# A change to a kernel

A Trainium2 kernel in Tile. Each change is traced through the code before it is run; then its result is given, and at the end why.

## The inputs

From the reference program:

~~~python
D_MODEL = 1024
BATCH = 1
SEQ = 1024
DEPTH = 2
N_MIXERS = 2
N_LRU_LAYERS = (DEPTH + N_MIXERS - 1) // N_MIXERS
N_RWKV_LAYERS = DEPTH // N_MIXERS
D_RNN = 1280
LRU_BLOCKS = 10
LRU_BLOCK = D_RNN // LRU_BLOCKS
CONV_WIDTH = 4
LRU_C = 8.0
LRU_MIN_RAD = 0.9
LRU_MAX_RAD = 0.999
RW_HEAD = 64
RW_HEADS = D_MODEL // RW_HEAD
LORA_DECAY = 64
LORA_AAA = 64
LORA_MV = 32
LORA_GATE = 160
N_SHIFT_MIX = 6
RW_GN_EPS = 64e-5
D_FF = ((8 * D_MODEL // 3 + 255) // 256) * 256
D_PLE = 256
RMS_EPS = 1e-6
_first_inputs = first_inputs
_narrow_inputs = first_inputs
DEPTH_2 = 1
D_MIX = D_MODEL
D_SSM = D_MIX // 2
D_ATTN = D_MIX // 2
SSM_GROUP_CH = 16
SSM_GROUPS = D_SSM // SSM_GROUP_CH
SSM_STATE = 64
HEAD_DIM = 64
N_HEADS = D_ATTN // HEAD_DIM
KV_HEADS = 2
Q_PER_KV = N_HEADS // KV_HEADS
WINDOW = 128
BLOCK = 128
EPS = 1e-6
SPLIT_SIZES = (D_SSM, D_SSM, N_HEADS * HEAD_DIM, KV_HEADS * HEAD_DIM, KV_HEADS * HEAD_DIM, D_ATTN)
D_IN = sum(SPLIT_SIZES)
def setup_inputs(seed=0):
    out = dict(first_inputs(seed))
    for name, value in second_inputs(seed + 1).items():
        if name != "x":
            out[name + "_2"] = value
    return out
def setup_inputs(seed=0):
    import zlib
    import numpy as np
    out = dict(_drawn_inputs(seed))
    spreads = {}
    factors = {'ssm_b_glu_2': 8.0, 'attn_sinks_2': 3.68, 'pl_b_gate_2': 8.0}
    for name, (base, spread) in spreads.items():
        noise = np.random.default_rng([zlib.crc32(name.encode()), seed]).standard_normal(out[name].shape)
        drawn = base * np.exp(spread * noise) if base else spread * noise
        out[name] = jnp.asarray(drawn.astype(out[name].dtype))
    for name, factor in factors.items():
        out[name] = (out[name] * factor).astype(out[name].dtype)
    return out
~~~

## The kernel

This version passes the check below. Parts that the changes do not touch are left out, as marked.

~~~python
from collections import deque
from contextlib import ExitStack
import concourse.bass as bass
import concourse.tile as tile
from concourse import mybir
from concourse.masks import make_identity
F32 = mybir.dt.float32
F32R = mybir.dt.float32r
I32 = mybir.dt.int32
AF = mybir.ActivationFunctionType
ALU = mybir.AluOpType
ADD, SUB, MUL, MAX = ALU.add, ALU.subtract, ALU.mult, ALU.max
T = 1024
D = 1024
KD = 8
HALF = 512
# ... lines 17 to 21 left out
class Weights:
    def __init__(self, nc, ctx, tc, bufs=3, raw=2):
# ... lines 24 to 37 left out
        for s0, s1, src in parts:
# ... lines 39 to 41 left out
    def _split(self, i):
# ... lines 43 to 47 left out
        self.nc.scalar.copy(out=hi[s], in_=t[s])
# ... lines 49 to 54 left out
        self.ready.append((self.view(hi, kp, nk, m), self.view(lo, kp, nk, m)))
# ... lines 56 to 58 left out
    @staticmethod
# ... lines 60 to 78 left out
class Kernel:
# ... lines 80 to 82 left out
    def vec_list(self):
        i = self.i
        L = []
        def add(name, ap, rows):
            L.append((name, ap, rows))
# ... lines 88 to 121 left out
    def load_vecs(self, pool):
# ... lines 123 to 125 left out
        for name, ap, rows in L:
            if n + rows > 128 or name in ("lru_b_in", "norm_ffn"):
                chunks.append((cur, n))
                cur, n = [], 0
            cur.append((name, ap, rows, n))
            n += rows
        chunks.append((cur, n))
# ... lines 133 to 149 left out
    def t512(self, tag, bufs=2, dt=F32, n=HALF, pool=None):
# ... lines 151 to 155 left out
    def mm3(self, ps, w, x, nk, kofs=0, start=True, stop=True, kp=128, m=128):
        hi, lo = w
        for k in range(nk):
            xh, xl = x(k)
            a, b = hi[0:kp, kofs + k, 0:m], lo[0:kp, kofs + k, 0:m]
            mm = self.nc.tensor.matmul
            mm(ps, a, xh, start=start and k == 0, stop=False)
            mm(ps, a, xl, start=False, stop=False)
            mm(ps, b, xh, start=False, stop=stop and k == nk - 1)
    def split(self, hi, lo, src):
        self.nc.scalar.copy(out=hi, in_=src)
        self.nc.vector.tensor_tensor(out=lo, in0=src, in1=f32(hi), op=SUB)
    def split3(self, out, src, q):
        self.nc.scalar.copy(out=out[0:96, :], in_=src[0:96, :])
        r = slice(32 * q, 32 * q + 32)
        self.nc.vector.tensor_tensor(out=out[r, :], in0=src[r, :], in1=f32(out[r, :]), op=SUB)
    def norm_begin(self, pool, gain):
        if not isinstance(pool, dict):
# ... lines 174 to 176 left out
    def norm_add(self, s, k, half, h=None):
        self.norm_split(s, k, half, h)
        self.norm_sq(s, k, half)
    def norm_split(self, s, k, half, h=None):
# ... lines 181 to 191 left out
        if half not in s["acc"]:
# ... lines 193 to 207 left out
        s["rstd"][half] = r
    def norm_done(self, s, half):
        self.deferred.append(lambda: self.norm_rstd(s, half))
    def xof(self, s, half):
# ... lines 212 to 217 stand in the diff
        h = self.h[m, half]
        self.nc.vector.tensor_tensor(out=h, in0=ps, in1=h, op=ADD)
    def load_x(self, yp):
        nc = self.nc
# ... lines 222 to 224 left out
        for half in range(2):
# ... lines 226 to 237 left out
        for half in range(2):
# ... lines 239 to 269 left out
        tt = nc.vector.tensor_tensor
        v10 = lambda n, o=0: self.vecs[:, self.vcol[n] + o:self.vcol[n] + o + 10]
        self.cb = pool.tile([128, 10], F32, name="convb")
        tt(out=self.cb, in0=v10("lru_conv_w"), in1=v10("lru_conv_w", 10), op=ADD)
        for q in (20, 30):
            tt(out=self.cb, in0=self.cb, in1=v10("lru_conv_w", q), op=ADD)
        tt(out=self.cb, in0=self.cb, in1=v10("lru_b_in", 10), op=MUL)
        tt(out=self.cb, in0=self.cb, in1=v10("lru_conv_b"), op=ADD)
# ... lines 278 to 295 left out
    def hawk(self, yp):
        def ht(tag, bufs=2, dt=F32, n=HALF):
# ... lines 298 to 300 left out
        tt, act = nc.vector.tensor_tensor, nc.scalar.activation
# ... lines 302 to 320 left out
        def rec_conv(j, half):
# ... lines 322 to 332 left out
            st[j, half].update(X=X, xs=(xh, xl))
        def gate(j, half, w):
# ... lines 335 to 337 left out
            G = ht("hG", 2)
            tt(out=G, in0=p, in1=n0["rstd"][half], op=MUL)
            act(out=G, in_=G, func=AF.Gelu_apprx_tanh, bias=self.v("lru_b_in", j))
            st[j, half]["G"] = G
# ... lines 342 to 381 left out
            nc.gpsimd.tensor_tensor(out=I, in0=I, in1=s["G"], op=MUL)
# ... lines 383 to 461 left out
    @staticmethod
# ... lines 463 to 477 left out
        tt = nc.vector.tensor_tensor
# ... lines 479 to 513 left out
    def load_p(self, r, src, pool, halves=(0, 1)):
        nc = self.nc
        for half in halves:
            t = pool.tile([128, 4, 256], F32, tag="pin", name="pin", bufs=1)
            nc.scalar.dma_start(out=t, in_=src[half * 512:(half + 1) * 512, :].rearrange("(t p) c -> p t c", p=128))
            yield
            for k in range(2):
# ... lines 521 to 525 left out
                nc.scalar.copy(out=hi, in_=p)
                nc.vector.tensor_tensor(out=lo, in0=p, in1=f32(hi), op=SUB)
                r[k, half] = (hi, lo)
    def ple_weights(self, i, halves):
        wg = self.i["ple_w_gate"][i].rearrange("(k p) m -> p k m", p=128)
        wp = self.i["ple_w_proj"][i].rearrange("(k p) m -> p k m", p=128)
        for m in range(8):
            s = slice(m * 128, (m + 1) * 128)
            self.W.add(("pg", i, m, halves), [(0, 8, wg[:, :, s])], 128, 8, 128)
            self.W.add(("pp", i, m, halves), [(0, 2, wp[:, :, s])], 128, 2, 128)
    def ple(self, i, nin, pp, fin, halves, last=None, px=None):
        nc = self.nc
        tt = nc.vector.tensor_tensor
        if px is None:
            px = {}
            for _ in self.load_p(px, self.i["p"][i, 0], pp, halves):
                yield
        for m in range(8):
            w = self.W.get(("pg", i, m, halves))
            s = {}
            for half in halves:
# ... lines 547 to 549 left out
                t = self.t512("fg", 2, pool=pp)
# ... lines 551 to 557 left out
            w = self.W.get(("pp", i, m, halves))
# ... lines 559 to 569 left out
    def rw_setup(self):
# ... lines 571 to 577 left out
        self.arD = [d.tile([8, 128, 1024], F32, name=f"arD{h}") for h in range(2)]
        self.kbD = [d.tile([8, 128, 1024], F32, name=f"kbD{h}") for h in range(2)]
        self.vD = d.tile([8, 128, D], F32, name="vD")
        self.ntD = [d.tile([16, 8, 64, 64], F32, name=f"ntD{h}") for h in range(2)]
        self.ttD = [d.tile([2, 16, 8, 32, 32], F32, name=f"ttD{h}") for h in range(2)]
        self.t1D = [d.tile([16, 8, 32, 32], F32, name=f"t1D{h}") for h in range(2)]
        self.sgD = d.tile([160, T], F32, name="sgD")
        self.qD = d.tile([8, 128, T], F32, name="qD")
    def rw_consts(self, pool):
# ... lines 587 to 605 left out
        for par in range(2):
            r, a = (0, 1) if par == 0 else (1, 0)
            nc.gpsimd.tensor_copy(out=self.gmask[:, par, r * 64:(r + 1) * 64], in_=inc)
            nc.gpsimd.tensor_copy(out=self.gmask[:, par, a * 64:(a + 1) * 64], in_=st)
# ... lines 610 to 616 stand in the diff
        r = lambda ap: ap.rearrange("(k p) m -> p k m", p=128)
        wk, wr, wv = r(i["rw_w_rkv"][0, 1]), r(i["rw_w_rkv"][0, 0]), r(i["rw_w_rkv"][0, 2])
        sl = lambda j: slice(j * 128, (j + 1) * 128)
        for j in range(8):
# ... lines 621 to 625 left out
        for f in range(4):
            for q in range(2):
                W.add(("rv", half, f, q), [(0, 4, wv[:, 4 * q:4 * q + 4, f * 256:(f + 1) * 256])], 128, 4, 256)
# ... lines 629 to 631 left out
    def rw_shift(self, half, ap):
# ... lines 633 to 635 left out
        hs = slice(half * HALF, (half + 1) * HALF)
        xn, dx = self.xnd = [], []
        self.mixpool, self.nmix, self.mix2 = ap, 0, []
        for k in range(8):
            x = ap.tile([128, HALF + 1], F32, tag=f"xn{k}", name="xn")
            nc.sync.dma_start(out=x[:, 1:], in_=self.hD[k, :, hs])
# ... lines 642 to 650 left out
            xn.append(x)
            dx.append(d)
            yield
        for k in range(8):
            self.mix2.append(self.rw_mix(2, k, None))
# ... lines 656 to 665 left out
    def rw_proj(self, half, ap):
        nc = self.nc
        act = nc.scalar.activation
        hs = slice(half * HALF, (half + 1) * HALF)
        def at(tag, bufs=2, dt=F32, n=HALF):
# ... lines 671 to 675 left out
        for j in range(8):
# ... lines 677 to 679 left out
            nc.scalar.copy(out=t, in_=p)
            act(out=sq, in_=t, func=AF.Square, scale=self.v("rw_k_k", j))
            nc.tensor.matmul(pn[0:16, :], self.hsel[:, j, :], sq, start=j == 0, stop=j == 7)
            nc.sync.dma_start(out=self.kD[j, :, hs], in_=t)
# ... lines 684 to 688 left out
        nc.sync.dma_start(out=self.rnD[:, hs], in_=t[0:16, :])
        lo = at("lo", 1)
        def lora(name, c, r, f):
# ... lines 692 to 695 left out
            if f is None:
                nc.scalar.copy(out=lo[r, :], in_=p[0:64, :])
            else:
                act(out=lo[r, :], in_=p[0:64, :], func=f)
        lora("rw1", 1, slice(0, 64), AF.Tanh)
        yield
        x = mix(0)
        for j in range(8):
# ... lines 704 to 706 left out
            nc.scalar.copy(out=t, in_=p)
            nc.sync.dma_start(out=self.rD[j, :, hs], in_=t)
            yield
        lora("ra1", 4, slice(64, 128), None)
        nc.sync.dma_start(out=self.loD[:, hs], in_=lo)
        yield
        x = mix(3)
        for f in range(4):
            w = [self.W.get(("rv", half, f, 0)), self.W.get(("rv", half, f, 1))]
            for q in range(4):
                p = self.psum()
                for k in range(8):
                    wh, wl = w[k // 4][0][:, k % 4, :], w[k // 4][1][:, k % 4, :]
                    xh, xl = (t[:, q * 128:(q + 1) * 128] for t in x[k])
                    mm = nc.tensor.matmul
                    mm(p[:, 0:256], xh, wh, start=k == 0, stop=False)
                    mm(p[:, 0:256], xl, wh, start=False, stop=False)
                    mm(p[:, 0:256], xh, wl, start=False, stop=k == 7)
                vt = at("vt", 2, n=256)
                nc.scalar.copy(out=vt, in_=p[:, 0:256])
                nc.sync.dma_start(out=self.vD[half * 4 + q, :, f * 256:(f + 1) * 256], in_=vt)
                yield
        x = mix(5)
        for q, m in ((0, 128), (1, 32)):
# ... lines 731 to 735 left out
            nc.sync.dma_start(out=self.sgD[q * 128:q * 128 + m, hs], in_=t[0:m, :])
            yield
    def rw_elem(self, half, ap):
        nc = self.nc
        tt, ts, stt, act = (nc.vector.tensor_tensor, nc.vector.tensor_scalar,
                            nc.vector.scalar_tensor_tensor, nc.scalar.activation)
        gtt = nc.gpsimd.tensor_tensor
        hs = slice(half * HALF, (half + 1) * HALF)
        def at(tag, bufs=2, dt=F32, n=HALF):
            return self.t512(tag, bufs, dt, n, ap)
        halves = (slice(0, 64), slice(64, 128))
        X, W2 = (at("xw", 1, F32R), at("xa", 1, F32R)), (at("w2", 1, F32R, 1024), at("a2", 1, F32R, 1024))
        wl = at("w2l", 1, F32R, 1024)
        for e, n in ((0, "rw_w2"), (1, "rw_a2")):
            t = at("t_s", 1)
            for r in halves:
                nc.sync.dma_start(out=t[r, :], in_=self.loD[halves[e], hs])
            nc.scalar.copy(out=X[e], in_=t)
            r = halves[1 - e]
            tt(out=X[e][r, :], in0=t[r, :], in1=f32(X[e][r, :]), op=SUB)
            for q in range(2):
                t = at("t_s", 1)
                s = slice(q * 512, (q + 1) * 512)
                for r in halves:
                    nc.sync.dma_start(out=t[r, :], in_=self.i[n][0, :, s])
                nc.scalar.copy(out=W2[e][:, s], in_=t)
# ... lines 762 to 767 left out
        for j in range(8):
            kr, rr, nb = at("kr", 2), at("rr", 1), at("nb", 1)
            nc.sync.dma_start(out=kr, in_=self.kD[j, :, hs])
            nc.sync.dma_start(out=rr, in_=self.rD[j, :, hs])
            for e in range(2):
                nc.sync.dma_start(out=nb[e * 64:(e + 1) * 64, :],
                                  in_=self.rnD[2 * j + e:2 * j + e + 1, hs].to_broadcast([64, HALF]))
            pw, pa = self.psum("g"), self.psum("g")
            js = slice(j * 128, (j + 1) * 128)
# ... lines 777 to 781 left out
            AR = ap.tile([128, 4, 4, 64], F32, tag="AR", name="AR", bufs=2)
            KB = ap.tile([128, 4, 4, 64], F32, tag="KB", name="KB", bufs=2)
            R, K = AR[:, :, 0:4:3, :], KB[:, :, 0:4:3, :]
            A, B = AR[:, :, 1:3, :], KB[:, :, 1:3, :]
# ... lines 786 to 794 left out
            nc.vector.tensor_copy(out=self.dec[:, half, :, j:j + 1].rearrange("p (a b) c -> p a b c", b=2),
# ... lines 796 to 806 left out
            nc.sync.dma_start(out=self.arD[half][j], in_=AR.rearrange("p a b c -> p (a b c)"))
            nc.sync.dma_start(out=self.kbD[half][j], in_=KB.rearrange("p a b c -> p (a b c)"))
# ... lines 809 to 816 left out
            pe = [self.psum("zy0"), self.psum("zy1")]
            for ch in range(8):
                cp, par = ch // 2, ch % 2
                o = 64 if par == 0 else 0
                for e in range(2):
                    rows = slice(e * 64, e * 64 + 64)
                    nc.tensor.matmul(pe[e][o:o + 64, cp * 64:cp * 64 + 64], KB[rows, cp, 1 + par, :],
                                     AR[rows, cp, 1 + par, :], start=True, stop=True)
            for e in range(2):
                tt(out=nt[:, e * 256:(e + 1) * 256].rearrange("p (a b) -> p a b", b=64),
                   in0=pe[e][:, 0:256].rearrange("p (a b) -> p a b", b=64),
                   in1=self.mstrict.unsqueeze(1).to_broadcast([128, 4, 64]), op=MUL)
            for sd in range(2):
                par = 1 - sd
                dst = self.ntD[half][2 * j:2 * j + 2, par:8:2].rearrange("e c s t -> s (e c) t")
                nc.sync.dma_start(out=dst, in_=nt[sd * 64:(sd + 1) * 64, :].rearrange("p (a b) -> p a b", b=64))
# ... lines 833 to 840 left out
    def rw_lanes(self, half, b, ap):
# ... lines 842 to 845 left out
        src = self.ntD[half].rearrange("je c s t -> (je c) s t")
        for d in range(2):
            nc.sync.dma_start(out=N[d * 64:(d + 1) * 64],
                              in_=src[b * 64:(b + 1) * 64, d * 32:(d + 1) * 32, d * 32:(d + 1) * 32])
# ... lines 850 to 852 left out
        for s in range(31):
            r, c = 31 - s, s + 1
            p = P[:, 0:r * c].rearrange("p (t x) -> p t x", x=c)
            nc.vector.tensor_tensor(out=p, in0=N[:, s, s + 1:32].unsqueeze(2).to_broadcast([128, r, c]),
                                    in1=X[:, s:s + 1, 0:c].to_broadcast([128, r, c]), op=MUL)
# ... lines 858 to 865 left out
        nc.sync.dma_start(out=self.t1D[half].rearrange("je c t x -> (je c) (t x)")[b * 64:(b + 1) * 64],
                          in_=f2(X[0:64]))
        yield
    def rw_b(self, half, bp):
        nc = self.nc
        tt = nc.vector.tensor_tensor
        mm = nc.tensor.matmul
        self.lnw = bp.tile([128, D], F32, name="lnw")
        self.lnb = bp.tile([128, D], F32, name="lnb")
        for t, n in ((self.lnw, "rw_ln_w"), (self.lnb, "rw_ln_b")):
            nc.sync.dma_start(out=t, in_=self.i[n].to_broadcast([128, D]))
        st = {}
        def odd(t, e, a=0, n=16):
# ... lines 879 to 892 stand in the diff
        def load_cp(cp):
            s = st.setdefault(("cp", cp), {})
            V = bp.tile([128, D], F32, tag="V", name="V", bufs=2)
            nc.sync.dma_start(out=V, in_=self.vD[half * 4 + cp])
            TT = bp.tile([128, 16, 64], F32, tag="TT", name="TT", bufs=2)
            T1 = bp.tile([128, 16, 32], F32, tag="T1", name="T1", bufs=1)
            for sd in range(2):
                r = sd * 64
                nc.gpsimd.memset(TT[r + 32:r + 64, :, 0:32], 0.0)
                for e in range(2):
                    c, h = 2 * cp + (1 - sd + e) % 2, slice(e, 16, 2)
                    nc.sync.dma_start(out=TT[r:r + 32, h, 32:64],
                                      in_=self.ntD[half][h, c, 0:32, 32:64].rearrange("j s t -> s j t"))
                    for d in range(2):
                        nc.sync.dma_start(out=TT[r + 32 * d:r + 32 * d + 32, h, 32 * d:32 * d + 32],
                                          in_=self.ttD[half][d, h, c].rearrange("j x t -> x j t"))
                    nc.sync.dma_start(out=T1[r:r + 32, h], in_=self.t1D[half][h, c].rearrange("j t x -> t j x"))
            s.update(V=V, TT=TT, T1=T1)
# ... lines 911 to 930 stand in the diff
                r = slice(sd * 64, sd * 64 + 32)
                nc.scalar.copy(out=TT[r, :, 32:64], in_=p[r, :].rearrange("p (h t) -> p h t", t=32))
        def gram(c):
# ... lines 934 to 955 stand in the diff
        load(0)
        load_cp(0)
        load(1)
        gram(0)
        merge(0)
        kbt(0)
        yield
        Y = None
        for c in range(8):
            s = st[c]
            cp = c // 2
# ... lines 967 to 1013 stand in the diff
                if c % 2 == 1:
                    merge((c + 1) // 2)
# ... lines 1016 to 1028 stand in the diff
            if c < 6:
                load(c + 2)
            if c % 2 == 1:
                self.rw_gn(half, cp, Y, st["cp", cp]["V"], bp)
                yield
    @staticmethod
    def rv(c):
        return slice(0, 64) if c % 2 == 0 else slice(64, 128)
    @staticmethod
    def ru(c):
        return slice(64, 128) if c % 2 == 0 else slice(0, 64)
    def rw_gn(self, half, cp, Y, V, bp):
        nc = self.nc
        tt = nc.vector.tensor_tensor
        h3 = lambda t: t.rearrange("p (h v) -> p h v", v=64)
        bc = lambda t: t.unsqueeze(2).to_broadcast([128, 16, 64])
        m = bp.tile([128, 16], F32, tag="gm", name="gm", bufs=2)
        q = bp.tile([128, D], F32, tag="gq", name="gq", bufs=1)
        nc.vector.tensor_reduce(out=m, in_=h3(Y), axis=mybir.AxisListType.X, op=ADD)
        nc.vector.tensor_scalar(out=m, in0=m, scalar1=1.0 / 64, scalar2=None, op0=MUL)
        tt(out=h3(Y), in0=h3(Y), in1=bc(m), op=SUB)
        nc.scalar.activation(out=q, in_=Y, func=AF.Square)
        nc.vector.tensor_reduce(out=m, in_=h3(q), axis=mybir.AxisListType.X, op=ADD)
        nc.scalar.activation(out=m, in_=m, func=AF.Sqrt, scale=1.0 / 64, bias=self.gneps)
        nc.vector.reciprocal(out=m, in_=m)
        tt(out=h3(Y), in0=h3(Y), in1=bc(m), op=MUL)
        tt(out=Y, in0=Y, in1=self.lnw, op=MUL)
        b = self.bonus[:, half, cp, :]
        nc.gpsimd.tensor_tensor(out=h3(q), in0=h3(V), in1=bc(b), op=MUL)
# ... lines 1058 to 1065 stand in the diff
        t0 = half * HALF + cp * 128
        nc.sync.dma_start(out=self.qD[:, :, t0:t0 + 128].rearrange("j p x -> p j x"), in_=o)
    def rw_weights_c(self, half):
        i, W = self.i, self.W
        wo = i["rw_w_o"][0].rearrange("(k p) m -> p k m", p=128)
# ... lines 1071 to 1074 left out
    def rw_sg(self, half, cp_):
        nc = self.nc
        hs = slice(half * HALF, (half + 1) * HALF)
        t = self.t512("sg", 2, pool=cp_)
        nc.scalar.dma_start(out=t, in_=self.sgD[0:128, hs])
# ... lines 1080 to 1082 left out
        for a in range(3):
            nc.scalar.dma_start(out=t[32 * a:32 * a + 32, :], in_=self.sgD[128:160, hs])
# ... lines 1085 to 1087 left out
    def rw_q(self, half, cp_, bufs):
        self.qt = []
        for a in range(4):
# ... lines 1091 to 1093 left out
            self.qt.append(t)
            yield
    def rw_c(self, half, op, nout, qs):
        nc = self.nc
        tt = nc.vector.tensor_tensor
        hs = slice(half * HALF, (half + 1) * HALF)
# ... lines 1100 to 1116 left out
        for m in range(8):
            wm = self.W.get(("ro", half, m))
            h = self.h[m, half]
            nc.sync.dma_start(out=h, in_=self.hD[m, :, hs])
# ... lines 1121 to 1138 left out
        ts, tt, stt = self.nc.vector.tensor_scalar, self.nc.vector.tensor_tensor, self.nc.vector.scalar_tensor_tensor
# ... lines 1140 to 1149 left out
        tt(out=p, in0=p, in1=r, op=MUL)
        tt(out=p, in0=p, in1=r, op=ADD)
# ... lines 1152 to 1154 left out
        tt(out=out, in0=p, in1=ni.bitcast(F32), op=MUL)
    def acc_sincos(self, so, co, z, tp, shape):
        ts, tt, stt = self.nc.vector.tensor_scalar, self.nc.vector.tensor_tensor, self.nc.vector.scalar_tensor_tensor
# ... lines 1158 to 1164 left out
        tt(out=w, in0=r, in1=r, op=MUL)
        ts(out=s, in0=w, scalar1=-1.9515295891e-4, scalar2=8.3321608736e-3, op0=MUL, op1=ADD)
        tt(out=s, in0=s, in1=w, op=MUL)
        stt(out=s, in0=s, scalar=-1.6666654611e-1, in1=w, op0=ADD, op1=MUL)
        tt(out=s, in0=s, in1=r, op=MUL)
        tt(out=s, in0=s, in1=r, op=ADD)
        ts(out=c, in0=w, scalar1=2.443315711809948e-5, scalar2=-1.388731625493765e-3, op0=MUL, op1=ADD)
        tt(out=c, in0=c, in1=w, op=MUL)
        stt(out=c, in0=c, scalar=4.166664568298827e-2, in1=w, op0=ADD, op1=MUL)
        tt(out=c, in0=c, in1=w, op=MUL)
# ... lines 1175 to 1182 left out
        tt(out=r, in0=a, in1=b, op=ADD)
        ts(out=w, in0=r, scalar1=-1.0, scalar2=1.0, op0=MUL, op1=ADD)
        ts(out=b, in0=m, scalar1=2.0, scalar2=None, op0=ALU.is_equal)
        tt(out=a, in0=a, in1=b, op=ADD)
# ... lines 1187 to 1202 left out
    def s5_prep(self, tp):
        nc, i = self.nc, self.i
        tt, ts = nc.vector.tensor_tensor, nc.vector.tensor_scalar
# ... lines 1206 to 1220 left out
        for g in range(2):
            nc.sync.dma_start(out=st[g * 64:(g + 1) * 64, :], in_=ls[:, g, :].to_broadcast([64, 16]))
        yield
        S = [128, 16]
        step, zr, zi, er, cz, sz, t0 = (sm(f"s{q}") for q in range(7))
        self.acc_exp(step, st, tp, S)
        tt(out=zr, in0=lr, in1=step, op=MUL)
        tt(out=zi, in0=li, in1=step, op=MUL)
# ... lines 1229 to 1233 left out
        tt(out=pw[1][0], in0=er, in1=cz, op=MUL)
        tt(out=pw[1][1], in0=er, in1=sz, op=MUL)
# ... lines 1236 to 1239 left out
        tt(out=t0, in0=er, in1=er, op=MUL)
        tt(out=self.rho, in0=t0, in1=t0, op=MUL)
# ... lines 1242 to 1246 left out
        tt(out=den, in0=lr, in1=lr, op=MUL)
        tt(out=t0, in0=li, in1=li, op=MUL)
        tt(out=den, in0=den, in1=t0, op=ADD)
# ... lines 1250 to 1252 left out
        tt(out=f[0], in0=nr, in1=lr, op=MUL)
        tt(out=t0, in0=ni, in1=li, op=MUL)
        tt(out=f[0], in0=f[0], in1=t0, op=ADD)
        tt(out=f[1], in0=ni, in1=lr, op=MUL)
        tt(out=t0, in0=nr, in1=li, op=MUL)
        tt(out=f[1], in0=f[1], in1=t0, op=SUB)
# ... lines 1259 to 1262 left out
        for a in range(4):
            bq = [tp.tile([128, 4, 16], F32, name=n, tag=n) for n in ("br", "bi")]
            for t, n in zip(bq, ("ssm_b_re_2", "ssm_b_im_2")):
                src = i[n][0].rearrange("(p g) n c -> g n p c", g=2)
# ... lines 1267 to 1269 left out
            for t, n in zip(cq, ("ssm_c_re_2", "ssm_c_im_2")):
                src = i[n][0].rearrange("g c n -> (g c) n").rearrange("(t r) n -> t r n", r=128)
# ... lines 1272 to 1285 left out
    def s5_pairs(self, tp, p0, bq, cq, f, pw, dT):
        nc = self.nc
        tt, ts = nc.vector.tensor_tensor, nc.vector.tensor_scalar
# ... lines 1289 to 1315 left out
        for p in range(2):
            M = tp.tile([128, 5, 128], F32, tag="s5M", name="s5M", bufs=1)
            ps = self.psum()
# ... lines 1319 to 1362 left out
        for n, c0, tiles in self.B2:
# ... lines 1364 to 1367 left out
        for half in range(2):
            for m in range(4):
                W.add(("glu", half, m), [(0, 4, wglu[:, :, sl(m)])], 128, 4, 128)
        for half in range(2):
            for m in range(8):
                W.add(("b2o", half, m), [(0, 8, wout[:, :, sl(m)])], 128, 8, 128)
        for half in range(2):
# ... lines 1375 to 1420 left out
    def b2_proj(self, s, bp, names):
        nc = self.nc
        tt = nc.vector.tensor_tensor
        for n, c0, tiles in self.B2:
            if n not in names:
                continue
            for m in range(tiles):
                w = self.W.get(("b2" + n, m))
                for half in range(2):
# ... lines 1430 to 1433 left out
                    hs = slice(half * HALF, (half + 1) * HALF)
# ... lines 1435 to 1459 left out
        for half in range(2):
# ... lines 1461 to 1471 left out
        tt, gt = nc.vector.tensor_tensor, nc.gpsimd.tensor_tensor
# ... lines 1473 to 1535 left out
    def attn(self, bp):
        nc = self.nc
        tt, ts, stt, act = (nc.vector.tensor_tensor, nc.vector.tensor_scalar,
                            nc.vector.scalar_tensor_tensor, nc.scalar.activation)
        self.attn_consts(bp)
        X = mybir.AxisListType.X
        def scores(n, g):
# ... lines 1543 to 1556 left out
            mx, nm, den, es = (bp.tile([128, 4], F32, tag=f"am{q}", name="am", bufs=2) for q in range(4))
# ... lines 1558 to 1604 left out
    def mix_in(self, xp, hg, m, half, src, sig=None):
        tt = self.nc.vector.tensor_tensor
# ... lines 1607 to 1610 left out
        tt(out=z, in0=z, in1=src, op=MUL)
# ... lines 1612 to 1614 left out
    def b2_mix(self, xp, hg, half):
        nc = self.nc
        hs = slice(half * HALF, (half + 1) * HALF)
        gs = []
# ... lines 1619 to 1629 left out
    def b2_out(self, op, s, half):
        nc = self.nc
        stt = nc.vector.scalar_tensor_tensor
        for m in range(8):
# ... lines 1634 to 1637 left out
            for n, k in enumerate(order):
                xh, xl = self.mx[k, half]
                mm = nc.tensor.matmul
                mm(p, hi[:, k, :], xh, start=n == 0, stop=False)
                mm(p, hi[:, k, :], xl, start=False, stop=False)
                mm(p, lo[:, k, :], xh, start=False, stop=n == 7)
            t = self.t512(f"mo{m}_{half}", 1, pool=op)
            nc.scalar.copy(out=t, in_=p)
# ... lines 1646 to 1673 left out
    def b2_gate(self, px, tp, half):
        nc = self.nc
        tt = nc.vector.tensor_tensor
        for m in range(8):
# ... lines 1678 to 1689 left out
            nc.scalar.copy(out=o, in_=p)
# ... lines 1691 to 1698 left out
    def psum_pools(self, es, aux="aux", **bufs):
        self.ps = es.enter_context(self.tc.tile_pool(name="ps", bufs=1, space=bass.MemoryType.PSUM, reuse_waits="tile"))
        self.ps_bufs = bufs or {"mm": 6, "aux": 2}
        self.aux_tag = aux
    @staticmethod
# ... lines 1704 to 1714 left out
    def pool(self, name, side="left"):
        return self.tc.tile_pool(name=name, bufs=1, reuse_waits="tile", side=side)
# ... lines 1717 to 1726 left out
    def rw_norm_in(self, k, half):
# ... lines 1728 to 1738 left out
        if k == 7:
# ... lines 1740 to 1745 left out
            self.deferred.append(f)
    def block1(self, go):
        both, blocks = self.both, self.ffn_blocks
# ... lines 1749 to 1766 left out
        with ExitStack() as es:
            left, right, psum = ExitStack(), ExitStack(), ExitStack()
            self.psum_pools(psum)
# ... lines 1770 to 1778 left out
            with self.pool("pp") as pp:
                go(self.ple(0, n2, pp, self.rw_norm_in, (0,)))
            right.close()
            self.rw_consts(right.enter_context(self.pool("rst", "right")))
            xs = ExitStack()
            with self.pool("mid") as mp:
                f = self.ffn(0, n1, n2, mp, f0[1])
# ... lines 1786 to 1792 stand in the diff
            with self.pool("mid") as mp:
                with self.pool("elem", "right") as ep:
                    go(both((self.rw_elem(0, ep), 50), (self.ffn(0, n1, n2, mp, f0[2]), 32)))
            def rest():
                with self.pool("mid") as mp:
                    yield from self.ffn(0, n1, n2, mp, f0[3])
# ... lines 1799 to 1809 stand in the diff
                go(r)
                left.close()
                hs = ExitStack()
                hg = {0: es.enter_context(self.pool("hg0"))}
                self.new_h(hs.enter_context(self.pool("h0")), (0,))
                n1 = self.norm_begin(hg, lambda k: self.v("norm_ffn", 8 + k))
                n2 = self.norm_begin(hg, lambda k: self.v("norm_ple", 8 + k))
                with self.pool("c0") as cp:
                    q = self.rw_q(0, cp, 4)
# ... lines 1819 to 1823 left out
                    go(both((c, 12), (self.rw_shift(1, xp), 20)))
            with self.pool("proj") as pp:
                go(self.rw_proj(1, pp))
            xs.close()
# ... lines 1828 to 1835 stand in the diff
                self.new_h(hs.enter_context(self.pool("h1", "right")), (1,))
                f = self.ffn(1, n1, n2, mp, f1[2])
                for _ in range(8):
                    next(f)
# ... lines 1840 to 1846 left out
            psum.close()
            self.psum_pools(es)
            with self.pool("c1") as cp:
                go(self.rw_c(1, cp, n1, q))
            cs.close()
# ... lines 1852 to 1854 left out
            with self.pool("pp") as pp:
                with self.pool("mid") as mp:
                    f = self.ffn(1, n1, n2, mp, f1[4])
                    px = {}
                    go(both((self.load_p(px, self.i["p"][1, 0], pp), 3), (f, 16)))
                go(self.ple(1, n2, pp, lambda m, half: self.b2_norm_in(s, m, half), (0, 1),
                            lambda k, half: self.norm_split(s, k, half), px))
            hs.close()
            self.block2(go, s, hg)
    def block2(self, go, s, hg):
        both = self.both
        with ExitStack() as es:
# ... lines 1867 to 1869 left out
            gsp = gss.enter_context(self.pool("gs", "right"))
# ... lines 1871 to 1896 left out
            gss.close()
            bps.close()
            pp = es.enter_context(self.pool("p2"))
# ... lines 1900 to 1903 left out
            go(both((self.b2_out(op, s, 0), 8), (self.load_p(px, self.i["p_2"][0, 0], pp), 3)))
# ... lines 1905 to 1933 left out
~~~

## The check

Each version is built for the chip and then run in the instruction-level simulator with its race detector on. The run must end, and the outputs must be finite and agree with the reference within bounds. A version can fail by a data race, a semaphore race, a deadlock, NaN or inf, wrong values, a read of memory that it has not written, or a refusal by the build. The simulator fills memory that was never written with NaN and refuses most reads of bytes that still belong to an earlier tile. Tile gives a tile its slot at its first write; tiles of one tag take their slots in the order in which the code first writes them, while other ready work may be reordered; a deadlock over slots is found when the kernel is built.

## Change 1, to the kernel above

~~~diff
--- before.py
+++ after.py
@@ -212,6 +212,8 @@
         return lambda k: (s["hi"][k, half], s["lo"][k, half])
     def psum(self, tag="mm"):
         return self.ps.tile([128, HALF], F32, tag=tag, name=tag, bufs=self.ps_bufs[tag])
+    def psum2(self):
+        return self.ps.tile([128, 2, HALF], F32, tag="gg", name="gg", bufs=self.ps_bufs["gg"])
     def aux(self):
         return self.psum(self.aux_tag)
     def add_h(self, m, half, ps):
@@ -610,7 +612,7 @@
         self.dec = pool.tile([128, 2, 8, 8], F32, name="dec")
         self.bonus = pool.tile([128, 2, 4, 16], F32, name="bonus")
         self.xcar = pool.tile([128, 8], F32, name="xcar")
-        self.S = pool.tile([128, 8, 128], F32, name="S")
+        self.S = pool.tile([128, 8, 64], F32, name="S")
         nc.gpsimd.memset(self.S, 0.0)
     def rw_weights_proj(self, half):
         i, W = self.i, self.W
@@ -879,14 +881,15 @@
             return t.rearrange("p (h v) -> p h v", v=64)[:, a + e:a + n:2, :]
         def load(c):
             s = st.setdefault(c, {})
-            for nm, src in (("AR", self.arD), ("KB", self.kbD)):
-                t = bp.tile([128, 8, 128], F32, tag=nm, name=nm, bufs=2)
-                nc.sync.dma_start(out=t[0:64], in_=src[half][:, 0:64, c * 128:(c + 1) * 128].rearrange("j p x -> p j x"))
-                for a in range(2):
-                    o = c * 128 + (1 - a) * 64
-                    nc.sync.dma_start(out=t[64:128, :, a * 64:(a + 1) * 64],
-                                      in_=src[half][:, 64:128, o:o + 64].rearrange("j p x -> p j x"))
-                s[nm] = t
+            AR = bp.tile([128, 8, 128], F32, tag="AR", name="AR", bufs=2)
+            nc.sync.dma_start(out=AR, in_=self.arD[half][:, :, c * 128:(c + 1) * 128].rearrange("j p x -> p j x"))
+            KB, src = bp.tile([128, 8, 128], F32, tag="KB", name="KB", bufs=2), self.kbD[half]
+            nc.sync.dma_start(out=KB[0:64], in_=src[:, 0:64, c * 128:(c + 1) * 128].rearrange("j p x -> p j x"))
+            for a in range(2):
+                o = c * 128 + (1 - a) * 64
+                nc.sync.dma_start(out=KB[64:128, :, a * 64:(a + 1) * 64],
+                                  in_=src[:, 64:128, o:o + 64].rearrange("j p x -> p j x"))
+            s.update(AR=AR, KB=KB)
             s["ST"] = bp.tile([128, D], F32, tag="ST", name="ST", bufs=2)
             for e in range(2):
                 nc.sync.dma_start(out=odd(s["ST"][self.rv(c + e), :], e), in_=odd(self.vD[half * 4 + c // 2, self.rv(c), :], e))
@@ -911,20 +914,21 @@
         def merge(cp):
             s = st["cp", cp]
             TT, T1 = s["TT"], s["T1"]
-            p = self.psum("g")
-            for sd in range(2):
-                r = sd * 64
-                for h in range(16):
+            pp = self.psum2()
+            p = pp[:, 0, :]
+            for h in range(16):
+                for sd in range(2):
+                    r = sd * 64
                     mm(p[r + 32:r + 64, h * 32:h * 32 + 32], TT[r:r + 32, h, 32:64], T1[r:r + 32, h, :],
                        start=True, stop=True)
             X = bp.tile([128, 512], F32, tag="mX", name="mX", bufs=1)
             for sd in range(2):
                 r = slice(sd * 64 + 32, sd * 64 + 64)
                 nc.scalar.copy(out=X[r, :], in_=p[r, :])
-            p = self.psum("g")
-            for sd in range(2):
-                r = sd * 64
-                for h in range(16):
+            p = pp[:, 1, :]
+            for h in range(16):
+                for sd in range(2):
+                    r = sd * 64
                     mm(p[r:r + 32, h * 32:h * 32 + 32], X[r + 32:r + 64, h * 32:h * 32 + 32],
                        TT[r + 32:r + 64, h, 32:64], start=True, stop=True)
             for sd in range(2):
@@ -934,22 +938,23 @@
             s = st[c]
             s["G"] = bp.tile([128, 16, 128], F32, tag="G", name="G", bufs=2)
             for g in range(2):
-                p = [self.psum("g"), self.psum("g")]
+                p = self.psum2()
                 for q in range(4):
                     for a in range(2):
                         for e in range(2):
                             r, o = slice(e * 64, e * 64 + 64), slice((a + e) % 2 * 64, (a + e) % 2 * 64 + 64)
-                            mm(p[e][o, q * 128:(q + 1) * 128], s["KB"][r, 4 * g + q, o], s["AR"][r, 4 * g + q, :],
+                            mm(p[o, e, q * 128:(q + 1) * 128], s["KB"][r, 4 * g + q, o], s["AR"][r, 4 * g + q, :],
                                start=True, stop=True)
+                par = c % 2
                 for e in range(2):
-                    par = (c + e) % 2
-                    tt(out=s["G"][:, 8 * g + e:8 * g + 8:2, :], in0=p[e].rearrange("p (h x) -> p h x", x=128),
+                    tt(out=s["G"][:, 8 * g + e:8 * g + 8:2, :], in0=p[:, e, :].rearrange("p (h x) -> p h x", x=128),
                        in1=self.gmask[:, par:par + 1, :].to_broadcast([128, 4, 128]), op=MUL)
         def kbt(c):
             s = st[c]
             s["KT"] = bp.tile([128, D], F32, tag="KT", name="KT", bufs=1)
+            pp = self.psum2()
             for g in range(2):
-                p = self.psum("g")
+                p = pp[:, g, :]
                 for j in range(4 * g, 4 * g + 4):
                     nc.tensor.transpose(p[:, (j % 4) * 128:(j % 4 + 1) * 128], s["KB"][:, j, :], self.ident)
                 nc.scalar.copy(out=s["KT"][:, g * 512:(g + 1) * 512], in_=p)
@@ -967,47 +972,49 @@
             TT = st["cp", cp]["TT"]
             rv, ru = [self.rv(c), self.rv(c + 1)], [self.ru(c), self.ru(c + 1)]
             G, AR, KT, ST = s["G"], s["AR"], s["KT"], s["ST"]
-            par = [c % 2, (c + 1) % 2]
-            ga, gr = [(64, 0)[x] for x in par], [(0, 64)[x] for x in par]
+            ga, gr = (64, 0) if c % 2 == 0 else (0, 64)
             if c % 2 == 0 and cp < 3:
                 load_cp(cp + 1)
             Z = bp.tile([128, D], F32, tag="Z", name="Z", bufs=1)
-            zy = []
             gs = lambda g: slice(g * 512, (g + 1) * 512)
             hs = lambda h: slice(h * 64, h * 64 + 64)
+            zy = [self.psum("zy0"), self.psum("zy1")]
             for g in range(2):
-                p = self.psum(f"zy{g}")
-                zy.append(p)
                 for j in range(4 * g, 4 * g + 4):
-                    mm(p[:, (j % 4) * 128:(j % 4 + 1) * 128], AR[:, j, :], self.S[:, j, :], start=j % 4 == 0,
-                       stop=False, skip_group_check=True)
+                    for a in range(2):
+                        for e in range(2):
+                            r, o = slice(e * 64, e * 64 + 64), slice((a + e) % 2 * 64, (a + e) % 2 * 64 + 64)
+                            mm(zy[e][o, hs(j)], AR[r, j, a * 64:(a + 1) * 64], self.S[r, j, :], start=j == 0,
+                               stop=False, skip_group_check=True)
                 for h in range(8 * g, 8 * g + 8):
                     e = h % 2
-                    mm(p[ru[e], hs(h % 8)], G[rv[e], h, ga[e]:ga[e] + 64], ST[rv[e], hs(h)],
+                    mm(zy[e][ru[e], hs(h // 2)], G[rv[e], h, ga:ga + 64], ST[rv[e], hs(h)],
                        start=False, stop=False, skip_group_check=True)
-                (nc.scalar.copy if g == 0 else nc.vector.tensor_copy)(out=Z[:, gs(g)], in_=p)
-            yield
+                for e in range(2):
+                    (nc.scalar.copy if e == 0 else nc.vector.tensor_copy)(
+                        out=odd(Z, e, 8 * g, 8), in_=zy[e][:, g * 256:(g + 1) * 256].rearrange("p (h v) -> p h v", v=64))
+            yield
+            pp = self.psum2()
             for g in range(2):
-                p = self.psum("g")
+                p = pp[:, g, :]
                 for h in range(8 * g, 8 * g + 8):
                     e = h % 2
                     mm(p[ru[e], hs(h % 8)], TT[ru[e], h, :], Z[ru[e], hs(h)], start=True, stop=True)
                 for e in range(2):
                     (nc.scalar.copy if e == 0 else nc.vector.tensor_copy)(out=odd(ST[ru[e], :], e, 8 * g, 8),
                                                                           in_=odd(p[ru[e], :], e, 0, 8))
+            pp = self.psum2()
             yield
             for g in range(2):
-                ps = self.psum("g")
+                ps = pp[:, g, :]
                 for h in range(8 * g, 8 * g + 8):
                     r = slice((h % 2) * 64, (h % 2) * 64 + 64)
                     mm(ps[r, (h % 8 // 2) * 64:(h % 8 // 2 + 1) * 64], KT[:, h * 64:h * 64 + 64],
                        ST[:, h * 64:h * 64 + 64], start=True, stop=True)
-                for e in range(2):
-                    r = slice(e * 64, e * 64 + 64)
-                    Sv = self.S[r, 4 * g:4 * g + 4, r]
-                    tt(out=Sv, in0=ps[r, 0:256].rearrange("p (j v) -> p j v", v=64), in1=Sv, op=ADD)
-                    tt(out=Sv, in0=Sv, in1=self.dec[r, half, c, 4 * g:4 * g + 4].unsqueeze(2).to_broadcast([64, 4, 64]),
-                       op=MUL)
+                Sv = self.S[:, 4 * g:4 * g + 4, :]
+                tt(out=Sv, in0=ps[:, 0:256].rearrange("p (j v) -> p j v", v=64), in1=Sv, op=ADD)
+                tt(out=Sv, in0=Sv, in1=self.dec[:, half, c, 4 * g:4 * g + 4].unsqueeze(2).to_broadcast([128, 4, 64]),
+                   op=MUL)
             yield
             if c < 7:
                 gram(c + 1)
@@ -1016,13 +1023,13 @@
             if c % 2 == 0:
                 Y = bp.tile([128, D], F32, tag="Y", name="Y", bufs=1)
             for g in range(2):
-                p = zy[g]
                 for h in range(8 * g, 8 * g + 8):
                     e = h % 2
-                    mm(p[rv[e], hs(h % 8)], G[:, h, gr[e]:gr[e] + 64], ST[:, hs(h)],
+                    mm(zy[e][rv[e], hs(h // 2)], G[:, h, gr:gr + 64], ST[:, hs(h)],
                        start=False, stop=True, skip_group_check=True)
                 for e in range(2):
-                    nc.scalar.copy(out=odd(Y[rv[0], :], e, 8 * g, 8), in_=odd(p[rv[e], :], e, 0, 8))
+                    nc.scalar.copy(out=odd(Y[rv[0], :], e, 8 * g, 8),
+                                   in_=zy[e][rv[e], g * 256:(g + 1) * 256].rearrange("p (h v) -> p h v", v=64))
             yield
             if c < 7:
                 kbt(c + 1)
@@ -1058,8 +1065,9 @@
         nc.gpsimd.tensor_tensor(out=q, in0=q, in1=self.lnb, op=ADD)
         tt(out=Y, in0=Y, in1=q, op=ADD)
         o = bp.tile([128, 8, 128], F32, tag="gq", name="gq", bufs=1)
+        pp = self.psum2()
         for g in range(2):
-            p = self.psum("g")
+            p = pp[:, g, :]
             for j in range(4 * g, 4 * g + 4):
                 nc.tensor.transpose(p[:, (j % 4) * 128:(j % 4 + 1) * 128], Y[:, j * 128:(j + 1) * 128], self.ident)
             nc.scalar.copy(out=o[:, 4 * g:4 * g + 4, :], in_=p.rearrange("p (j x) -> p j x", x=128))
@@ -1786,7 +1794,8 @@
                 next(f)
                 go(both((f, 15), (self.rw_shift(0, xs.enter_context(self.pool("xn", "right"))), 20)))
             psum.close()
-            self.psum_pools(psum, "mm", mm=3, g=3, zy0=1, zy1=1)
+            rw, rwb = dict(mm=3, g=3, zy0=1, zy1=1), dict(mm=2, gg=2, zy0=1, zy1=1)
+            self.psum_pools(psum, "mm", **rw)
             with self.pool("proj", "right") as pp:
                 go(self.rw_proj(0, pp))
             xs.close()
@@ -1799,11 +1808,15 @@
                 with self.pool("pp") as pp:
                     yield from self.ple(0, n2, pp, self.rw_norm_in, (1,))
             r, n = rest(), 0
+            psum.close()
+            self.psum_pools(psum, "mm", **rwb)
             with self.pool("rwb", "right") as bp:
                 for i, _ in enumerate(self.rw_b(0, bp)):
                     while n < i * 39 / 37:
                         next(r, None)
                         n += 1
+            psum.close()
+            self.psum_pools(psum, "mm", **rw)
             xp = xs.enter_context(self.pool("xn", "right"))
             with self.pool("sg", "right") as sp:
                 self.rw_sg(0, sp)
@@ -1828,8 +1841,12 @@
             with self.pool("mid") as mp, self.pool("elem", "right") as ep:
                 go(both((self.rw_elem(1, ep), 50), (self.ffn(1, n1, n2, mp, f1[0]), 32)))
             with self.pool("mid") as mp:
+                psum.close()
+                self.psum_pools(psum, "mm", **rwb)
                 with self.pool("rwb", "right") as bp:
                     go(both((self.rw_b(1, bp), 37), (self.ffn(1, n1, n2, mp, f1[1]), 32)))
+                psum.close()
+                self.psum_pools(psum, "mm", **rw)
                 right.close()
                 hg[1] = es.enter_context(self.pool("hg1", "right"))
                 b2n = es.enter_context(self.pool("b2n", "right"))
~~~

### Trace

1. The hunks in order.
- `psum2` adds a two-bank tile of tag `gg`.
- `S` shrinks from `[128, 8, 128]` to `[128, 8, 64]`.
- `load` reads AR in one DMA with no half swap. KB keeps its swap.
- `merge`, `gram`, `kbt`, the TT and S steps and `rw_gn` move from `g` tiles to `gg` planes. `merge` interleaves `sd` inside `h`.
- `gram` masks with `par = c % 2`.
- The state product becomes four 64x64 matmuls per j into `zy[e]`, and the G products also go to `zy[e]`.
- Z and Y copies read 256-column runs.
- `block1` closes and reopens PSUM around both `rw_b` calls.

2. Do the banks fit? `[128, 2, 512]` F32 is 4096 bytes, or two banks. `rwb` takes mm 2 + gg 2x2 + zy0 1 + zy1 1 = 8 banks. `rw` takes 3+3+1+1 = 8. Each plane is one bank, and no matmul output crosses a plane: the last column is 511 in `p[o, e, q*128:(q+1)*128]` at q=3. Space closes.

3. Can `gg` deadlock? `gram` writes pair g=0, reads it by two `tt`, then does the same for g=1. `merge` finishes with plane 1, and `kbt` with two copies. In the loop, the second `pp = self.psum2()` stands before a yield, but the slot comes at its first write. Its predecessor's reads, the ST copies, depend on nothing in the later tile. `zy` stays live until the Y copies, while `gram(c+1)` needs only `gg`. No cycle appears.

4. Layout of AR. `R = AR[:, :, 0:4:3, :]` and `A = AR[:, :, 1:3, :]` give an even chunk R at 0:64 and A at 64:128, and an odd chunk A then R. Without the swap this holds for both e. Then `ga, gr = (64, 0)` for even and `(0, 64)` for odd are right. The mask at par 0 has `inc` in columns 0:64, which is R; par 1 has it in 64:128. Both parities take the same `inc` and `st` rows, so the row order of K and B is irrelevant. The masks close.

5. State product at c=0, j=0. (a0,e0) writes zy0 partitions 0:64, (a0,e1) zy1 64:128, (a1,e0) zy0 64:128 and (a1,e1) zy1 0:64. A is a=1, landing at 64:128 for e=0 and 0:64 for e=1, which equals `ru`. At c=7, A is a=0, landing at 0:64 for e=0 and 64:128 for e=1, again `ru`. The indices agree.

6. Do the `start` flags destroy sums? `start=j == 0` fires once per bank half. The Trainium skill's PSUM page says it clears the bank's bits on the quadrants written. Each half has one start before any other column is used. At g=1, j=4 to 7 find clear bits and overwrite columns 256:512, leaving columns 0:256 for the Y step. Heads 2j+e use `hs(h // 2)` = column 64j. Values close.

7. The S update: `ps[:, 0:256]` has rows e*64 and columns j*64, both written for every g. `Sv` is `[128, 4, 64]`, and `dec[:, half, c, 4g:4g+4]` broadcasts to the same shape. One PSUM input is legal. The memset covers all of the smaller S, so the first read is defined. Z copies have 4 heads on each side, 4x64 = 256, over rows written by both values of a.

8. Which row tiles write each bank half? The state matmuls read rows `r = e*64`, so zy0 receives only rows 0:64 and zy1 only rows 64:128. The following instruction is `mm(zy[e][ru[e], hs(h // 2)], G[rv[e], h, ga:ga + 64], ST[rv[e], hs(h)]`.
- c=0: rv is 0:64 for e=0 and 64:128 for e=1. The same row tile meets each bank.
- c=1: rv[0] is 64:128 and ru[0] is 0:64. Rows 64:128 now write zy0 partitions 0:64, where (j=3, a=0, e=0) wrote from rows 0:64. For e=1, rows 0:64 write zy1 64:128, where rows 64:128 wrote.
- c=7 repeats c=1.

9. Does anything order these? Between (j=3,a0,e0) and G at h=0 stand three PE matmuls, with no copy and no other engine. The Z copies come only after all eight heads. The Trainium skill on PSUM says two TensorE writes from different row tiles of one tiling mode into one bank and quadrant raise the collision, and on TensorE it says matmuls on distinct tiles run concurrently about 4 ns apart, although starts and ends follow program order. The Tile framework gives TensorE pairs queue order only, which is not enough across row tiles. G at h=0 shares array tile (64,0) with (j=3,a1,e1), which may delay it, but that orders nothing formally against the row-0 write.

10. Did the old code have this pair? Its state product used K=128, `AR[:, j, :]`, occupying both row halves. Its G matmuls then kept one row half per output half. Its `gram` and `pe` in `rw_elem` give each row half its own bank. The new odd chunks are the first place where two 64-row tiles meet in one bank and quadrant.

11. The other mixed places. `merge` interleaved sends rows 0:32 to partitions 32:64 and rows 64:96 to 96:128: different quadrants. Its second stage goes from 32:64 to 0:32 and 96:128 to 64:96, also apart. The TT step maps ru[e] to ru[e]. `gram` keeps plane e for row half e. The Y product uses all 128 rows. The S step also uses K=128.

12. Reopening PSUM: `rest()` is suspended when `psum.close()` runs after `rw_b(0)`. Whether it holds a PSUM tile across a yield lies in the left-out lines of `ffn` and `ple`, as does the need for a third `mm` buffer. Neither can be settled. `self.psum` looks up the current pool, so new tiles are right.

13. Weighing: layouts, masks, flags and bank totals agree. The printed fault is the unordered pair of row tiles in zy0 and zy1 at each odd chunk, first at c=1. Whether the check sees it depends on how strictly it treats in-order matmuls. The unseen mm=2 pressure ranks below. The forecast is a PSUM conflict between matmuls, held with moderate confidence.

Verdict before the run: it fails with a data race (chance of passing: 42 in 100).

### Result

The version failed with a data race.

~~~text
PsumBankConflict: PSUM bank conflict (core 0): PE WRITE(zy0_13215) and the earlier PE WRITE(zy0_13215) both use PSUM bank 4, partitions 0-31, and nothing orders them: the earlier instruction is PE instruction #6158 and engine PE is only synchronized with PE instructions through #6139. PSUM collision: two Tensor Engine matmuls from different row tiles (stationary operands at SBUF partitions 0 and 64, tiling mode 64x64) write the same PSUM bank quadrant (partitions 0-63 and 0-63) without ordering. The PE array runs different row tiles of one tiling mode concurrently; on trn2 this is NRT error 1004 (PSUM_COLLISION) at 4 or more fp32 columns per matmul and silently wrong sums at 1-2 columns.
Prior Instruction I-13229 :  PE Matmult out=[dt.float32@zy0_13215_set+192:[[512, 64], [1, 64]]] in=[dt.float32@S_9019_set+192:[[512, 64], [1, 64]], dt.float32@AR_12703_set+384:[[1024, 64], [1, 64]]] start_tensor_calc=False stop_tensor_calc=False tile_size=(64, 64) tile_position=(0, 0) 
Current Instruction I-13233 :  PE Matmult wait:S[DMAHW7_49]>=976 out=[dt.float32@zy0_13215_set:[[512, 64], [1, 64]]] in=[dt.float32@ST_12709_set+65536:[[1024, 64], [1, 64]], dt.float32@G_13099_set+131072:[[2048, 64], [1, 64]]] start_tensor_calc=False stop_tensor_calc=False tile_size=(64, 64) tile_position=(64, 0) 
~~~

## Trying a fix

Steps 8 and 9 found this fault. I-13229 is the state matmul j=3, a=0, e=0 (`S_9019_set+192`, rows 0); I-13233 is the c=1, h=0 G product from rows 64. Both write zy0 partitions 0-63, with PE synchronized only through #6139. Another engine's read can separate the phases.

~~~diff
--- before.py
+++ after.py
@@ -987,4 +987,8 @@
                             mm(zy[e][o, hs(j)], AR[r, j, a * 64:(a + 1) * 64], self.S[r, j, :], start=j == 0,
                                stop=False, skip_group_check=True)
+            for e in range(2):
+                (nc.scalar.copy if e == 0 else nc.vector.tensor_copy)(
+                    out=odd(Z, e), in_=zy[e].rearrange("p (h v) -> p h v", v=64))
+            for g in range(2):
                 for h in range(8 * g, 8 * g + 8):
                     e = h % 2
~~~

All eight j finish before each whole bank is copied to Z. The first G product into either bank must wait for that copy, which waited for the state matmuls; no state matmul follows a G product in the chunk. The same engines then overwrite Z with the full sums. Bank and SBUF totals stay the same, and the new waits form no slot cycle. The remaining risk is a later fault in the second half, or wrong values. Chance of passing: 84 in 100.

The patched version passed the check.

The pass confirms that the added copies order the two row tiles; the patched version was not run on a chip. This cures the fault, since each G product waits for a copy that read all the finished state products of its own bank. Even chunks need no such wait. The first Z values are overwritten, and group 0's G products now also wait for group 1's state matmuls. A read by another engine between the phases is one cure, not the only one: by the code, G products in `gg` planes, added into Z, would keep the row tiles in separate banks. That was not run.

## Why change 1 failed

The PSUM page's rule decides the case: different row tiles of one mode may not write one bank and quadrant unordered, and queue order is not enough. Before the change the state product was K=128, and G kept one row half per output half, so no two 64-row tiles met there. By the page's rule a chip could be harmed: these matmuls write 64 fp32 columns, and the page gives error 1004 from 4 columns up.

The trace in hindsight. Steps 8 and 9 decided it, and the message bore them out. Step 13 left open how strictly in-order matmuls are checked; the message settles that. Step 12 rested on left-out lines of `ffn` and `ple`. The patched version leaves the PSUM reopening and mm=2 as the change wrote them, and it passed, so neither fails the check.

To carry over. When a K=128 matmul is split into 64-row matmuls that write a bank shared with others, accumulating or not, list the row half and output half of every writer for both chunk parities. Two row halves of one tiling mode meeting in one bank and quadrant need a real wait or an explicit drain between them, not queue order.
